# Start-up of the first block: first two weight tiles loaded and split in halves, interleaved early matmuls, moved norm side jobs, and a new order for the first output units

A Trainium2 kernel in raw Bass, reviewed for correctness before it was run.

## The reference

~~~python
import jax, jax.numpy as jnp
from jax import lax
import numpy as np
D_MODEL = 1024
BATCH = 1
SEQ = 2048
DEPTH = 1
DEC_BATCH = 1
DEC_SEQ = 64
PAST_LEN = 1024
CHUNK = 64
N_BRANCH = 4
W_BR = D_MODEL // 2
GMLP_CHUNK = 128
GMLP_HEADS = 4
GMLP_HD = W_BR // GMLP_HEADS
CONV_K = 31
POOL_WINDOWS = (2, 4, 8, 16)
POOL_GROUPS = len(POOL_WINDOWS)
POOL_GD = W_BR // POOL_GROUPS
POOL_STATE = max(POOL_WINDOWS) - 1
SHORT_K = 3
N_PARTS = 12
N_IN = N_PARTS * W_BR + N_BRANCH * D_MODEL
SPLITS = tuple(W_BR * i for i in range(1, N_PARTS + 1))
EPS = 1e-6
kernel_name = 'hybrid_gated_branch_streaming_step'
def rmsnorm(x, g):
    xf = x.astype(jnp.float32)
    r = lax.rsqrt(jnp.mean(xf * xf, axis=-1, keepdims=True) + EPS)
    return (xf * r).astype(x.dtype) * g
def layernorm(x, g, b):
    xf = x.astype(jnp.float32)
    mu = jnp.mean(xf, axis=-1, keepdims=True)
    var = jnp.mean(jnp.square(xf - mu), axis=-1, keepdims=True)
    return ((xf - mu) * lax.rsqrt(var + EPS)).astype(x.dtype) * g + b
def causal_depthwise(ext, w):
    c = ext.shape[-1]
    return lax.conv_general_dilated(ext, w[:, None, :].astype(ext.dtype), window_strides=(1,),
                                    padding='VALID', dimension_numbers=('NWC', 'WIO', 'NWC'),
                                    feature_group_count=c)
def gmlp_spatial(u, v, w_s, b_s):
    bsz, t, _ = v.shape
    ln = min(t, GMLP_CHUNK)
    n = t // ln
    mask = jnp.tril(jnp.ones((ln, ln), v.dtype))
    w = w_s[:, :ln, :ln] * mask
    vc = v.reshape(bsz, n, ln, GMLP_HEADS, GMLP_HD)
    mixed = jnp.einsum('hts,bnshc->bnthc', w, vc) + b_s[:, :ln].T[None, None, :, :, None]
    return u * mixed.reshape(bsz, t, W_BR)
def multiscale_pool(ext, start_pos, pool_w, pool_scale):
    bsz = ext.shape[0]
    t = ext.shape[1] - POOL_STATE
    xf = ext.astype(jnp.float32)
    cs = jnp.concatenate([jnp.zeros_like(xf[:, :1]), jnp.cumsum(xf, axis=1)], axis=1)
    pos = start_pos + jnp.arange(t)
    x_tok = xf[:, POOL_STATE:]
    outs = []
    for g, w in enumerate(POOL_WINDOWS):
        sl = slice(g * POOL_GD, (g + 1) * POOL_GD)
        hi = cs[:, POOL_STATE + 1:, sl]
        lo = cs[:, POOL_STATE + 1 - w:POOL_STATE + 1 - w + t, sl]
        cnt = jnp.minimum(pos + 1, w).astype(jnp.float32)[None, :, None]
        outs.append((hi - lo) / cnt - x_tok[:, :, sl])
    p = jnp.stack(outs, axis=2).astype(ext.dtype)
    p = jnp.einsum('btgc,gcd->btgd', p, pool_w).reshape(bsz, t, W_BR)
    return p * pool_scale
def trunk(x, conv_states, pool_states, short_states, start_pos, g_pre, g_post, w_in, b_gate,
          ln_v_g, ln_v_b, w_s, b_s, conv_b_w, conv_b_bias, ln_b_g, ln_b_b, pool_w, pool_scale,
          conv_d_w, w_branch, w_out):
    bsz, t, _ = x.shape
    new_conv, new_pool, new_short, v_rows = [], [], [], []
    for l in range(DEPTH):
        h = rmsnorm(x, g_pre[l])
        proj = h @ w_in[l]
        (a_u, a_v, a_z, b_a, b_b, b_z, c_x, c_z, d_b, d_c, d_x, d_z,
         gate_logits) = jnp.split(proj, SPLITS, axis=-1)
        v_n = layernorm(a_v, ln_v_g[l], ln_v_b[l])
        out_a = gmlp_spatial(a_u, v_n, w_s[l], b_s[l]) * jax.nn.silu(a_z)
        glu = b_a * jax.nn.sigmoid(b_b)
        ext_b = jnp.concatenate([conv_states[l], glu], axis=1)
        cb = causal_depthwise(ext_b, conv_b_w[l]) + conv_b_bias[l]
        out_b = jax.nn.silu(layernorm(cb, ln_b_g[l], ln_b_b[l])) * jax.nn.silu(b_z)
        ext_c = jnp.concatenate([pool_states[l], c_x], axis=1)
        out_c = multiscale_pool(ext_c, start_pos, pool_w[l], pool_scale[l]) * jax.nn.silu(c_z)
        ext_d = jnp.concatenate([short_states[l], d_c * d_x], axis=1)
        out_d = d_b * causal_depthwise(ext_d, conv_d_w[l]) * jax.nn.silu(d_z)
        gates = jax.nn.sigmoid(gate_logits + b_gate[l]).reshape(bsz, t, N_BRANCH, D_MODEL)
        merged = gates[:, :, 0] * (out_a @ w_branch[l, 0])
        merged = merged + gates[:, :, 1] * (out_b @ w_branch[l, 1])
        merged = merged + gates[:, :, 2] * (out_c @ w_branch[l, 2])
        merged = merged + gates[:, :, 3] * (out_d @ w_branch[l, 3])
        y = merged @ w_out[l]
        x = x + rmsnorm(y, g_post[l])
        new_conv.append(ext_b[:, -(CONV_K - 1):])
        new_pool.append(ext_c[:, -POOL_STATE:])
        new_short.append(ext_d[:, -(SHORT_K - 1):])
        v_rows.append(v_n)
    return x, jnp.stack(new_conv), jnp.stack(new_pool), jnp.stack(new_short), jnp.stack(v_rows)
def setup_inputs(seed: int = 0) -> dict:
    key = jax.random.key(seed)
    ks = jax.random.split(key, 22)
    n = jax.random.normal
    f32 = jnp.float32
    return {
        'x_prompt': n(ks[0], (BATCH, SEQ, D_MODEL), f32),
        'x_sample': n(ks[1], (DEC_BATCH, DEC_SEQ, D_MODEL), f32),
        'state_conformer_conv': 0.5 * n(ks[2], (DEPTH, DEC_BATCH, CONV_K - 1, W_BR), f32),
        'state_pool': n(ks[3], (DEPTH, DEC_BATCH, POOL_STATE, W_BR), f32),
        'state_short_conv': 0.5 * n(ks[4], (DEPTH, DEC_BATCH, SHORT_K - 1, W_BR), f32),
        'g_pre': 1.0 + 0.05 * n(ks[5], (DEPTH, D_MODEL), f32),
        'g_post': 1.0 + 0.05 * n(ks[6], (DEPTH, D_MODEL), f32),
        'w_in': n(ks[7], (DEPTH, D_MODEL, N_IN), f32) * D_MODEL ** -0.5,
        'b_gate': 0.02 * n(ks[8], (DEPTH, N_BRANCH * D_MODEL), f32),
        'ln_v_g': 1.0 + 0.05 * n(ks[9], (DEPTH, W_BR), f32),
        'ln_v_b': 0.02 * n(ks[10], (DEPTH, W_BR), f32),
        'w_s': n(ks[11], (DEPTH, GMLP_HEADS, GMLP_CHUNK, GMLP_CHUNK), f32) * GMLP_CHUNK ** -0.5,
        'b_s': 1.0 + 0.1 * n(ks[12], (DEPTH, GMLP_HEADS, GMLP_CHUNK), f32),
        'conv_b_w': n(ks[13], (DEPTH, CONV_K, W_BR), f32) * CONV_K ** -0.5,
        'conv_b_bias': 0.02 * n(ks[14], (DEPTH, W_BR), f32),
        'ln_b_g': 1.0 + 0.05 * n(ks[15], (DEPTH, W_BR), f32),
        'ln_b_b': 0.02 * n(ks[16], (DEPTH, W_BR), f32),
        'pool_w': n(ks[17], (DEPTH, POOL_GROUPS, POOL_GD, POOL_GD), f32) * POOL_GD ** -0.5,
        'pool_scale': 1.0 + 0.1 * n(ks[18], (DEPTH, W_BR), f32),
        'conv_d_w': n(ks[19], (DEPTH, SHORT_K, W_BR), f32) * SHORT_K ** -0.5,
        'w_branch': n(ks[20], (DEPTH, N_BRANCH, W_BR, D_MODEL), f32) * W_BR ** -0.5,
        'w_out': n(ks[21], (DEPTH, D_MODEL, D_MODEL), f32) * D_MODEL ** -0.5,
    }
def reference(x_prompt, x_sample, state_conformer_conv, state_pool, state_short_conv, g_pre, g_post,
              w_in, b_gate, ln_v_g, ln_v_b, w_s, b_s, conv_b_w, conv_b_bias, ln_b_g, ln_b_b,
              pool_w, pool_scale, conv_d_w, w_branch, w_out):
    assert x_sample.shape[1] <= CHUNK
    weights = (g_pre, g_post, w_in, b_gate, ln_v_g, ln_v_b, w_s, b_s, conv_b_w, conv_b_bias,
               ln_b_g, ln_b_b, pool_w, pool_scale, conv_d_w, w_branch, w_out)
    bp = x_prompt.shape[0]
    dt = x_prompt.dtype
    zc = jnp.zeros((DEPTH, bp, CONV_K - 1, W_BR), dt)
    zp = jnp.zeros((DEPTH, bp, POOL_STATE, W_BR), dt)
    zs = jnp.zeros((DEPTH, bp, SHORT_K - 1, W_BR), dt)
    y_prompt, conv_p, pool_p, short_p, _ = trunk(x_prompt, zc, zp, zs, 0, *weights)
    y_sample, conv_s, pool_s, short_s, v_s = trunk(x_sample, state_conformer_conv, state_pool,
                                                   state_short_conv, PAST_LEN, *weights)
    return (y_prompt, y_sample, conv_p, pool_p, short_p, conv_s, pool_s, short_s, v_s)
_drawn_inputs = setup_inputs
def setup_inputs(seed=0):
    import zlib
    import numpy as np
    out = dict(_drawn_inputs(seed))
    spreads = {}
    factors = {'state_short_conv': 8.768,
     'b_gate': 8.0,
     'ln_v_b': 2.725,
     'conv_b_bias': 6.788,
     'ln_b_g': 3.954,
     'ln_b_b': 23.286,
     'state_pool': 3.302,
     'pool_scale': 3.015,
     'b_s': 3.374}
    for name, (base, spread) in spreads.items():
        noise = np.random.default_rng([zlib.crc32(name.encode()), seed]).standard_normal(out[name].shape)
        drawn = base * np.exp(spread * noise) if base else spread * noise
        out[name] = __import__('jax').numpy.asarray(drawn.astype(out[name].dtype))
    for name, factor in factors.items():
        out[name] = (out[name] * factor).astype(out[name].dtype)
    return out
~~~

## The kernel before

This version passed the check below.

Parts that the change does not touch are left out, as marked.

~~~python
import concourse.bass as bass
from concourse import mybir
F32 = mybir.dt.float32
F32R = mybir.dt.float32r
ALU = mybir.AluOpType
ACT = mybir.ActivationFunctionType
P = 128
DM = 1024
WB = 512
SEQ = 2048
DEC = 64
KT = DM // P
CT = WB // P
CK = 31
CH = CK - 1
PH = 15
SH = 2
EPS = 1e-6
BLK = 512
TPB = BLK // P
NBLK = SEQ // BLK
WMAX = BLK + DEC
RING = 4
AHEAD = RING - 1
SECTIONS = [("B", 8), ("V", 4), ("C", 8), ("M", 8), ("G0", 16), ("D", 16), ("G1", 16),
            ("G2", 12), ("Z", 4), ("G2b", 4), ("G3", 16), ("O", 8)]
GATED = {"G0": (0, 0), "G1": (1, 0), "G2": (2, 0), "G2b": (2, 6), "G3": (3, 0)}
# ... lines 28 to 33 left out
UPB, MAIN = _u, _m
NU = UPB * NBLK
SEVEN = [("G0", 3), ("D", 8), ("G1", 4), ("G2", 4), ("Z", 2), ("G3", 4)]
PAIRS = [(n, q) for n, c in SEVEN for q in range(c)]
PAIR_TILE = [MAIN0["G2b"] if (n, q) == ("G2", 3) else MAIN0[n] + 2 * (q + (n == "G0")) for n, q in PAIRS]
PAIR_CHUNK = [0]
for _n, _q in PAIRS:
    PAIR_CHUNK.append(PAIR_CHUNK[-1] + (9 if _n[0] == "G" else 7))
NPAIR = len(PAIRS)
NCHUNK = PAIR_CHUNK[-1]
SEVEN_AT = UNIT0["G0"] + 4
SEVEN_UNITS = UNIT0["O"] - SEVEN_AT
SEVEN_SIGS = 42
CHUNKS = 8
TOK = 2
N1 = WMAX - TOK * P
TURN = (NCHUNK - 1) % CHUNKS // 2 + 1
SUM_AT = [0, 2, 4, 6, 8, 10, 12, 14, 16, 18, 20, 24, 26]
A_U, A_V, A_Z, B_A, B_B, B_Z, C_X, C_Z, D_B, D_C, D_X, D_Z = range(12)
BRANCHES = [2, 0, 3, 1]
OUTBUF = [0, 1, 0, 1]
COLS = {}
# ... lines 56 to 61 left out
NCOLS = _o
# ... lines 63 to 81 left out
SIDE = side_jobs()
def build(nc, x_t, x_rows, w_main, w_branch, cols, rows, bs_rows, ws_t, mask_t, pool_w, ident_in,
# ... lines 84 to 112 left out
    s_parts = nc.dram_tensor("s_parts", (NPAIR, P, 2, 4 * WB), F32).ap()
    split_main = nc.dram_tensor("split_main", (MAIN, P, 2, DM), F32).ap()
    split_branch = nc.dram_tensor("split_branch", (4 * KT, P, 2, WB), F32).ap()
    GL = CH + BLK + CH + DEC
# ... lines 117 to 121 left out
    EL = PH + BLK + PH + DEC + 2
# ... lines 123 to 180 left out
        t_lo[t] = sb(f"t_lo{t}", [P, CT, WMAX // 2], F32R, addr=t_at[2 * n + 1])
        t_sum[t] = sb(f"t_sum{t}", [P, CT, WMAX // 2], addr=t_at[2 * n + 1])
    assert at[0] <= nc.sbuf_usable_end, (at[0], nc.sbuf_usable_end)
    acc = nc.alloc_psum_tensor("acc", [P, 2, 2, 512], F32).ap()
    side = nc.alloc_psum_tensor("side", [P, 2, 1024], F32).ap()
    sem = nc.alloc_semaphore
    w_landed = [sem(f"w_landed{s}") for s in range(RING)]
    w_hi_done, w_lo_done = sem("w_hi_done"), sem("w_lo_done")
    first_loaded = sem("first_loaded")
    ones_set, xg_hi_done, xg_ready = sem("ones_set"), sem("xg_hi_done"), sem("xg_ready")
    pre_ready, raw_sig_ready = sem("pre_ready"), sem("raw_sig_ready")
    split_stored = [sem(f"split_stored{s}") for s in range(RING)]
    const_loaded, const_ready, halo_zeroed = sem("const_loaded"), sem("const_ready"), sem("halo_zeroed")
    acc_done = sem("acc_done")
    acc_free = [sem(f"acc_free{s}") for s in range(2)]
    side_done, side_free = sem("side_done"), sem("side_free")
    z_sig_ready, sig_used = sem("z_sig_ready"), sem("sig_used")
    cpy_used, ext_used = sem("cpy_used"), sem("ext_used")
    vn_ready, pooled_ready, sums_ready = sem("vn_ready"), sem("pooled_ready"), sem("sums_ready")
# ... lines 200 to 247 left out
    def side_pieces(j):
        return [(0, BLK), (BLK, DEC)] if j == NBLK - 1 else [(0, BLK)]
    def c1(name, i=0):
        return col[:, bass.ds(COLS[name] + i, 1)]
    def f(ap):
        return ap.bitcast(F32)
    EARLY = 6
    def xg_hi(k):
        return out_hi[k // CT][:, k % CT, 0:BLK]
    def xg_lo(k):
        return out_lo[k // CT][:, k % CT, 0:BLK]
    def raw(u):
        return cb[:, u, 0:BLK] if u < CT else zc[u - CT][:, 0:BLK]
    HALF = WMAX // 2
    c11, c12 = zc[0][:, 0:HALF], zc[0][:, HALF:WMAX]
    c21, c22 = zc[1][:, 0:HALF], zc[1][:, HALF:WMAX]
    def banks(p):
        if PAIRS[p][0] == "D" and PAIRS[p][1] % 2:
            return [side[:, n // 2, n % 2 * 512:n % 2 * 512 + HALF] for n in range(4)]
# ... lines 267 to 287 left out
    END_TILES = [(0, P), (P, P), (2 * P, N1 - 2 * P)]
# ... lines 289 to 291 left out
    Y_GROUPS = [(0, CT), (CT, KT)]
# ... lines 293 to 296 left out
    def out_bank(j, n):
# ... lines 298 to 300 left out
        return side[:, (k + n // 2) % 2, n % 2 * 512:n % 2 * 512 + 512]
    def load_x(eng, j):
        for b in range(KT // 2):
            eng.dma_start(xr[:, 2 * b:2 * b + 2, 0:width(j)],
                          x_t[:, 2 * b:2 * b + 2, j * BLK:j * BLK + width(j)]).then_inc(x_loaded[b], 16)
    def each(eng, start, end, body):
        if end - start == 1:
# ... lines 308 to 314 left out
    def _(sp):
        def raw_load(u, r, src, n):
            if not isinstance(u, int) or u >= RING:
                sp.wait_ge(w_lo_done, u - RING + 1)
            sp.dma_start(w_raw[r % RING][:, 0:n], src).then_inc(w_landed[r % RING], 16)
        def split_store(u, r, dst, n):
            sp.wait_ge(w_lo_done, u + 1)
            sp.dma_start(dst, f(w_pair[r % RING])[:, :, 0:n]).then_inc(split_stored[r % RING], 16)
        def split_load(u, r, src, n):
            sp.wait_ge(acc_done, u - RING + 1)
            sp.dma_start(f(w_pair[r % RING])[:, :, 0:n], src).then_inc(w_landed[r % RING], 16)
        def raw_rows(m):
            return w_main[bass.ds(m, 1), :, :].rearrange("o p n -> (o p) n")
        def raw_branch_rows(m):
            return w_branch[bass.ds(m, 1), :, :].rearrange("o p n -> (o p) n")
        def split_rows(m):
            return split_main[bass.ds(m, 1), :, :, :].rearrange("o p a n -> (o p) a n")
        def split_branch_rows(m):
            return split_branch[bass.ds(m, 1), :, :, :].rearrange("o p a n -> (o p) a n")
        raw_load(0, 0, raw_rows(MAIN0["B"]), DM)
        load_x(sp, 0)
        for name, count in SECTIONS:
            u0 = UNIT0[name]
            prev = [n for n, _ in SECTIONS][max(0, [n for n, _ in SECTIONS].index(name) - 1)]
            def store_before(u, r, i):
                if i > 0 or not isinstance(i, int):
                    owner, m0 = name, i * 4 - 4
                elif name == "B":
                    return
                else:
# ... lines 345 to 347 left out
                    if r % 2 == 0:
                        split_store(u - RING, r, split_rows(MAIN0[owner] + m), DM)
                    else:
                        split_store(u - RING, r, split_branch_rows(GATED[owner][0] * KT + GATED[owner][1] + m), WB)
                else:
                    split_store(u - RING, r, split_rows(MAIN0[owner] + m0 + r), DM)
            def body(i):
                for r in range(4):
                    u = u0 + i * 4 + r
                    if isinstance(u, int) and u == 0:
                        continue
                    if name[0] == "G" and r % 2:
                        raw_load(u, r, raw_branch_rows(GATED[name][0] * KT + GATED[name][1] + i * 2 + r // 2), WB)
                    elif name[0] == "G":
                        raw_load(u, r, raw_rows(MAIN0[name] + i * 2 + r // 2), DM)
                    else:
                        raw_load(u, r, raw_rows(MAIN0[name] + i * 4 + r), DM)
                    store_before(u, r, i)
            body(0)
            if name == "B":
                for dst, src in [(bs_bc[:, :, :], bs_rows.partition_broadcast(P)),
                                 (ws[:, :, :], ws_t), (tmp[:, 0:P], mask_t), (poolw[:, :, :], pool_w),
                                 (smp_g[:, :, :], st_conv), (smp_c[:, :, :], st_pool), (smp_d[:, :, :], st_short)]:
                    sp.dma_start(dst, src).then_inc(const_loaded, 16)
            if count > 4:
                each(sp, 1, count // 4, body)
        for r in range(4):
            split_store(UPB - 4 + r, r, split_rows(MAIN - 4 + r), DM)
        for r in range(4):
            sp.wait_ge(split_stored[r], 16 * (UPB // RING))
        def s_load(q):
            if q == 0:
                sp.wait_ge(w_lo_done, UPB)
            else:
                sp.wait_ge(s_stored, 32 * q)
            for t in range(2):
                sp.dma_start(w_raw[t][:, :], raw_rows(PAIR_TILE[q] + t)).then_inc(s_loaded, 16)
        def s_store(q):
            sp.wait_ge(s_lo_done, 2 * q + 2)
            for n, part in enumerate((s_hi, s_lo)):
                sp.dma_start(s_parts[q, :, n, :], f(part)).then_inc(s_stored, 16)
        def load_chunk(n, src):
            if n >= CHUNKS:
                sp.wait_ge(chunk_done, n - CHUNKS + 1)
            else:
                sp.wait_ge(acc_done, (NBLK - 1) * UPB + SEVEN_AT - RING + n // 2 + 1)
            sp.dma_start(f(chunk[n % CHUNKS]), src).then_inc(chunk_landed[n % CHUNKS], 16)
        def load_pair(p):
            g, (name, q) = PAIR_TILE[p], PAIRS[p]
# ... lines 397 to 401 left out
            for c, src in enumerate(srcs):
                load_chunk(PAIR_CHUNK[p] + c, src)
        def last_chunk(slot):
            return max(n for n in range(NCHUNK) if n % CHUNKS // 2 == slot)
        for j in range(1, NBLK):
            for name, count in SECTIONS:
# ... lines 408 to 429 left out
                if j == NBLK - 1 and name == "G0":
                    sp.wait_ge(s_stored, 32 * NPAIR)
                    for p in range(NPAIR):
                        load_pair(p)
        for m in (0, 1, 4, 2, 5, 3, 6, 7):
            if m < RING:
                slot = (m + TURN) % RING
                sp.wait_ge(chunk_done, last_chunk(slot) + 1)
                sp.dma_start(f(w_near)[:, slot, :, :], split_rows(MAIN0["O"] + m)).then_inc(w_landed[slot], 16)
            else:
                sp.wait_ge(chunk_done, PAIR_CHUNK[NPAIR - 1] + 6)
                sp.dma_start(f(w_far)[:, m - RING, :, :], split_rows(MAIN0["O"] + m)).then_inc(far_landed[m - RING], 16)
        for t in range(TOK):
            for hf in range(2):
                sp.wait_ge(tok_ready, 2 * t + hf + 1)
                sp.dma_start(y_rows[(NBLK - 1) * BLK + t * P:(NBLK - 1) * BLK + (t + 1) * P, hf * WB:(hf + 1) * WB], y_g[:, t, hf * WB:(hf + 1) * WB]).then_inc(tok_stored, 16)
        sp.wait_ge(tok_stored, 32 * TOK)
    @blk.gpsimd
    def _(pool):
        def lo(u, r, n, first=False):
            pool.wait_ge(w_hi_done, u + 1)
            s = r % RING
            pool.tensor_tensor(w_lo[s][:, 0:n], w_raw[s][:, 0:n], f(w_hi[s])[:, 0:n],
                               ALU.subtract).then_inc(w_lo_done, 1)
        def tick(u, r, like):
            if not isinstance(u, int) or u + AHEAD < UPB:
                lo(u + AHEAD, r + AHEAD, unit_tiles(like + AHEAD) * P)
        def s_pair_sums(q):
# ... lines 458 to 469 left out
            for t in range(2):
                pool.wait_ge(s_hi_done, 2 * q + t + 1)
                pool.tensor_tensor(s_lo[:, t * DM:(t + 1) * DM], w_raw[2 + t][:, :], f(s_hi)[:, t * DM:(t + 1) * DM],
                                   ALU.subtract).then_inc(s_lo_done, 1)
        powers = [0]
        def power(n, rows=P):
            powers[0] += 1
            pool.wait_ge(msq_ready, powers[0])
# ... lines 478 to 482 left out
        pool.memset(halo_d[:, :, :], 0.0)
        pool.drain().then_inc(halo_zeroed, 1)
        pool.wait_ge(halo_zeroed, 1)
        def h_part(j, k):
            pool.wait_ge(h_hi_done, j * KT + k + 1)
            w = width(j)
            pool.tensor_tensor(h_lo[:, k, 0:w], xr[:, k, 0:w], f(h_hi)[:, k, 0:w], ALU.subtract).then_inc(h_ready, 1)
        pool.wait_ge(w_lo_done, 2)
        lo(2, 2, DM)
        power(TPB + 1)
        for j in range(NBLK):
            last = j == NBLK - 1
            for name, count in SECTIONS:
                u0 = j * UPB + UNIT0[name]
                def body(i, like=0):
                    for r in range(4):
                        tick(u0 + i * 4 + r, r, u0 + like * 4 + r)
                n = count // 4
                q0 = (j - 1) * len(SUM_AT)
                if name in ("B", "V") and 0 < j < NBLK - 1:
                    s_pair_sums(q0 + (name == "V"))
                if name in ("B", "C", "O"):
                    for r in range(count):
                        if j == 0:
                            tick(u0 + r, r, u0 + r)
                            if name == "B" and 2 <= r < 6:
                                h_part(0, 2 * (r - 2))
                        if name == "B" and j and r == 1:
                            power(TPB + 1)
                        if name == "C" and r == 1:
                            power(n=TPB)
                        if name == "C" and r == 3 and last:
                            power(1, DEC)
                        if name == "O" and not last:
                            h_part(j + 1, r)
# ... lines 518 to 549 left out
    def _(act):
        def hi(u, r, n, first=False):
            s = r % RING
            act.wait_ge(w_landed[s], (u // RING + 1) * 16 if isinstance(u, int) else u)
            act.activation(w_hi[s][:, 0:n], w_raw[s][:, 0:n], ACT.Copy).then_inc(w_hi_done, 1)
        def tick(j, u, r, like):
            if j or isinstance(u, int) and u + AHEAD >= UPB:
# ... lines 557 to 559 left out
            if not isinstance(u, int) or u >= 1:
                act.wait_ge(acc_done, u)
            stored = (u - r) * (16 // RING) + (r + AHEAD) // RING * 16
            if not isinstance(u, int) or stored:
                act.wait_ge(split_stored[s], stored)
            act.wait_ge(w_landed[s], (u - r) * (16 // RING) + ((r + AHEAD) // RING + 1) * 16)
            act.activation(w_hi[s][:, 0:n], w_raw[s][:, 0:n], ACT.Copy).then_inc(w_hi_done, 1)
        def done(u):
            act.wait_ge(acc_done, u + 1)
        def s_cast(j, it, r):
            q, phase = s_pair(j, it)
            if phase == 0 and r == 0:
                act.wait_ge(s_summed, q + 1)
                for t in range(2):
                    act.activation(s_hi[:, t * DM:(t + 1) * DM], w_raw[2 + t][:, :], ACT.Copy).then_inc(s_hi_done, 1)
        def t_cast(t):
            act.wait_ge(t_summed, t)
            act.activation(t_hi[t][:, :, :], t_sum[t][:, :, :], ACT.Copy).then_inc(t_hi_done, 1)
        def copy_p1(p):
            if p and PAIRS[p - 1][0] in "DZ":
# ... lines 580 to 582 left out
            act.wait_ge(chunk_done, PAIR_CHUNK[p] + 1)
            act.activation(c22, banks(p)[0], ACT.Copy).then_inc(p1_copied, 1)
        def ln_sigmoid(c):
            act.wait_ge(ln_ready, (NBLK - 1) * CT + c + 1)
            if c >= 2:
                act.wait_ge(ln_used, c - 1)
            act.activation(ext[c % 2][:, 0:WMAX], cb[:, c, :], ACT.Sigmoid,
                           bias=c1("ln_b", c), scale=c1("ln_g", c)).then_inc(lnsig_ready, 1)
        def seven_pairs():
            for p, (name, q) in enumerate(PAIRS):
# ... lines 593 to 614 left out
        def sigmoid_and_copy(j, u, r, q, par, bias=0.0):
            sigmoid(j, u, r, q, par, z_sig_ready, bias)
            act.activation(tv(zc[par], j), accv(r % 2, j), ACT.Copy).then_inc(acc_free[r % 2], 1)
        def load_x_rows(j):
            act.dma_start(x_nat[:, :, :], x_rows[j * BLK:(j + 1) * BLK, :].rearrange("(t p) c -> p t c", p=P)
# ... lines 620 to 631 left out
            act.dma_start(rows_view(y_rows, j * TPB + a // 2, 2), x_nat[:, a // 2:b // 2, :]).then_inc(y_stored, 16)
        def h_part(j, k):
            act.wait_ge(xs_ready, j * KT + k + 1)
            w = width(j)
            act.activation(h_hi[:, k, 0:w], xr[:, k, 0:w], ACT.Copy).then_inc(h_hi_done, 1)
        for dst, src in [(col[:, :], cols), (ident[:, :], ident_in)]:
            act.dma_start(dst, src).then_inc(first_loaded, 16)
        act.wait_ge(halo_zeroed, 1)
        act.activation(halo_g[:, 0, :], halo_g[:, 0, :], ACT.Square)
        hi(0, 0, DM)
        act.wait_ge(first_loaded, 32)
        for k in range(KT):
            act.wait_ge(x_loaded[k // 2], 16)
            act.activation(xg_hi(k), xr[:, k, 0:BLK], ACT.Copy, scale=c1("g_pre", k)).then_inc(xg_hi_done, 1)
        hi(1, 1, DM)
        for k in range(KT):
            act.activation(merged[:, k, 0:BLK], xr[:, k, 0:BLK], ACT.Square).then_inc(sq_ready, 1)
            if k == 3:
                hi(2, 2, DM)
        def raw_sigmoid(c):
            act.wait_ge(pre_ready, c + 1)
            if c >= 2:
                act.wait_ge(sig_used, c - 1)
            act.activation(sig[c % 2][:, 0:BLK], raw(2 * c), ACT.Sigmoid).then_inc(raw_sig_ready, 1)
        for j in range(NBLK):
            last = j == NBLK - 1
            ub = j * UPB
            q0 = j * 64
            u0 = ub + UNIT0["B"]
            for r in range(8):
                u = u0 + r
                tick(j, u, r, u)
                if j == 0 and r < EARLY:
                    done(u)
                    act.activation(raw(u), acc[:, r % 2, 0, :], ACT.Copy).then_inc(acc_free[r % 2], 1)
                    for k in {2: (0, 1), 3: (2, 3, 4, 5), 4: (6, 7)}.get(r, ()):
                        h_part(0, k)
                    if r == EARLY - 1:
                        for c in range(EARLY // 2):
                            raw_sigmoid(c)
                elif r % 2 == 0:
                    sigmoid(j, u, r, q0 + r // 2, (r // 2) % 2, acc_free[r % 2])
                if j and r == 0:
                    act.wait_ge(h_ready, h_count(j, KT))
                    load_xres(j - 1)
# ... lines 677 to 684 left out
            for r in range(4):
# ... lines 686 to 688 left out
                if last and r == 3:
                    act.activation(v_smp[0:DEC, :], acc[0:DEC, 1, 0, :], ACT.Copy).then_inc(acc_free[1], 1)
                else:
                    act.drain().then_inc(acc_free[r % 2], 1)
            u0 = ub + UNIT0["C"]
            for r in range(8):
# ... lines 695 to 697 left out
                if r % 4 < 2:
# ... lines 699 to 702 left out
                    for n, (t0, m, c0, b, a0) in enumerate(pcs):
                        ins = act.activation(ext[c % 2][:, c0:c0 + m], acc[:, r % 2, b, a0:a0 + m], ACT.Copy)
                    ins.then_inc(acc_free[r % 2], 1)
                else:
                    sigmoid_and_copy(j, u, r, q0 + 4 + c, c % 2)
                s_cast(j, (UNIT0["C"] + r) // 4, r % 4)
            u0 = ub + UNIT0["M"]
            for r in range(8):
# ... lines 711 to 713 left out
                if r % 2 == 0:
                    done(u)
                    if j * 8 + c >= 2:
                        act.wait_ge(cpy_used, j * 8 + c - 1)
                    act.activation(tv(cpy[c % 2], j), accv(0, j), ACT.Copy).then_inc(acc_free[0], 1)
                else:
                    sigmoid_and_copy(j, u, r, q0 + 8 + c, c % 2)
# ... lines 721 to 822 left out
            for n in range(KT):
                out_done(n)
                act.activation(y_nat[:, n // 2, n % 2 * WB:(n % 2 + 1) * WB], out_bank(j, n), ACT.Copy).then_inc(o_taken, 1)
                if n in (1, 3):
                    act.drain().then_inc(acc_free[n // 2], KT // 2)
        j = NBLK - 1
        for g in range(2):
# ... lines 830 to 835 left out
    def _(dve):
        msqs = [0]
        def rstd_sum(j, k, half=False):
            full, rest = (2, N1 - 2 * P) if half else (TPB, DEC)
            dve.wait_ge(side_done, k + 1)
# ... lines 841 to 847 left out
            dve.drain().then_inc(side_free, 1)
        def rstd_diag(j, half=False, split=True):
            dve.wait_ge(rstd_ready, msqs[0])
            n = len(END_TILES) if half else n_tok(j)
# ... lines 852 to 861 left out
            ins.then_inc(diag_ready, 1)
        def rstd_rows(j, k, half=False, split=True):
            rstd_sum(j, k, half)
            rstd_diag(j, half, split)
# ... lines 866 to 881 left out
        def ready_at(s, half):
            dve.wait_ge(acc_free[s], half + 1)
        def result(j, buf, c, semaphore=None, before=None):
            w = width(j)
# ... lines 886 to 890 left out
            else:
                dve.drain()
            dve.tensor_tensor(lo, tmp[:, 0:w], f(hi), ALU.subtract).then_inc(res_ready, 1)
        def conv_step(j, t):
            dve.drain()
# ... lines 896 to 899 left out
                    if isinstance(t, int) and t == 0:
                        dve.tensor_scalar(dst, src, c1("conv_w", c * CK), c1("conv_bias", c), ALU.mult, ALU.add)
                    else:
                        dve.scalar_tensor_tensor(dst, src, c1("conv_w", c * CK + t), dst, ALU.mult, ALU.add)
        dve.memset(f(ones)[:, :], 1.0)
        dve.drain().then_inc(ones_set, 1)
        dve.memset(mean_dm[:, :], 1.0 / DM)
        dve.memset(mean_wb[:, :], 1.0 / WB)
        dve.memset(msq[:, :], 1.0)
        def w_low(u):
            dve.wait_ge(w_hi_done, u + 1)
            dve.tensor_tensor(w_lo[u][:, :], w_raw[u][:, :], f(w_hi[u]), ALU.subtract).then_inc(w_lo_done, 1)
        w_low(0)
        dve.wait_ge(first_loaded, 32)
        for k in range(KT):
            dve.wait_ge(xg_hi_done, k + 1)
            dve.scalar_tensor_tensor(xg_lo(k), xr[:, k, 0:BLK], c1("g_pre", k), f(xg_hi(k)),
                                     ALU.mult, ALU.subtract).then_inc(xg_ready, 1)
        w_low(1)
        for k in range(1, KT):
            dve.wait_ge(sq_ready, k + 1)
            dve.drain()
            dve.tensor_tensor(sq_x[:, 0:BLK], merged[:, 0, 0:BLK] if k == 1 else sq_x[:, 0:BLK],
                              merged[:, k, 0:BLK], ALU.add)
        dve.drain().then_inc(sumsq_ready, 1)
        rstd_rows(0, SIDE["H", 0], split=False)
        dve.wait_ge(const_loaded, 16 * 7)
        dve.tensor_tensor(ws[:, :, :], ws[:, :, :], tmp[:, 0:P].unsqueeze(1).to_broadcast([P, CT, P]), ALU.mult)
        dve.tensor_copy(poolw_hi[:, :, :], poolw[:, :, :])
        dve.drain()
        dve.tensor_tensor(poolw_lo[:, :, :], poolw[:, :, :], f(poolw_hi)[:, :, :], ALU.subtract)
        dve.wait_ge(halo_zeroed, 1)
        dve.drain().then_inc(const_ready, 1)
        row0 = side[:, (SIDE["H", 0] + 1) % 2, 0:BLK]
        dve.wait_ge(side_done, SIDE["H", 0] + 2)
        def h_odd(k):
            dve.wait_ge(h_hi_done, k + 1)
            dve.tensor_tensor(h_lo[:, k, 0:BLK], xr[:, k, 0:BLK], f(h_hi)[:, k, 0:BLK],
                              ALU.subtract).then_inc(h_odd_ready, 1)
        for k in range(KT):
            x_scaled(0, k, SIDE["H", 0] + 1)
            if k >= 3 and k % 2:
                h_odd(k - 2)
        h_odd(KT - 1)
        for j in range(NBLK):
            last = j == NBLK - 1
            ub = j * UPB
            w = width(j)
            dve.wait_ge(acc_done, ub + 2)
            dve.drain()
            dve.tensor_copy(glu[:, :, 0:CH], halo_g[:, :, :])
            if last:
                dve.tensor_copy(glu[:, :, CH + BLK:2 * CH + BLK], smp_g[:, :, :])
            for c in range(CT):
                u = ub + UNIT0["B"] + 2 * c
                if j == 0 and 2 * c < EARLY:
                    for s in range(2):
                        dve.wait_ge(acc_free[s], c + 1)
                    dve.drain()
                    dve.tensor_tensor(raw(u), raw(u), row0, ALU.mult).then_inc(pre_ready, 1)
# ... lines 960 to 973 left out
                ready_at(0, u // 2)
                dve.wait_ge(acc_done, u + 2)
                for t0, m, c0, b, a0 in pieces(j, CH):
                    ins = dve.tensor_tensor(glu[:, c, c0:c0 + m], acc[:, 1, b, a0:a0 + m],
                                            sig[c % 2][:, t0:t0 + m], ALU.mult)
                ins.then_inc(acc_free[1], 1)
                dve.drain().then_inc(sig_used, 1)
                if j:
# ... lines 982 to 992 left out
            for t in range(8 if last else 4):
                conv_step(j, t)
            dve.wait_ge(acc_done, ub + UNIT0["V"] + CT)
            for t in range(TPB):
                dve.bn_stats(stats[:, t, :], v_tile(t))
# ... lines 998 to 1520 left out
    def _(pe):
        skipped = [0]
        def weights_ready(j, u, slot):
            if j == 0:
                pe.wait_ge(w_lo_done, u + 1)
            else:
                pe.wait_ge(w_landed[slot], (u - slot - skipped[0]) * (16 // RING) + 16)
        def run_unit(j, u, half, r, rhs_hi, rhs_lo, nk, per_k=None):
            s, slot = r % 2, r % RING
            if not isinstance(half, int) or half >= 1:
                pe.wait_ge(acc_free[s], half)
            weights_ready(j, u, slot)
            for k in range(nk):
# ... lines 1534 to 1536 left out
                for n, (wt, mv_) in enumerate([(w_hi, rhs_hi), (w_hi, rhs_lo), (w_lo, rhs_hi)]):
                    for b, (t0, m) in enumerate(tiles(j)):
                        ins = pe.matmul(acc[:, s, b, 0:m], wt[slot][:, wk], mv_[:, k, t0:t0 + m],
                                        start=(k == 0 and n == 0), stop=(k == nk - 1 and n == 2))
            ins.then_inc(acc_done, 1)
        def section(j, name, start, end, body):
            u0 = j * UPB + UNIT0[name]
# ... lines 1544 to 1559 left out
        diags = [0]
        def row_job(j, k, split=True):
            slot_free(k)
            diags[0] += 1
# ... lines 1564 to 1597 left out
            sum_job(j, k, src, mean_dm[:, 0:1])
        def h_wait(j, k):
            if j == 0 and k % 2:
                pe.wait_ge(h_odd_ready, k // 2 + 1)
            elif j == 0:
                pe.wait_ge(h_ready, k // 2 + 1)
            else:
                pe.wait_ge(h_ready, h_count(j, k + 1))
        pe.wait_ge(ones_set, 1)
        for n in range(20):
            if n == 12:
                pe.wait_ge(w_hi_done, 1)
            pe.matmul(side[:, 1, 0:P], f(ones)[:, :], f(ones)[:, :], start=True, stop=True)
        def early_unit(u):
            s, slot = u % 2, u % RING
            if u >= 2:
                pe.wait_ge(acc_free[s], u // 2)
            weights_ready(0, u, slot)
            for k in range(KT):
                if u == 0:
                    pe.wait_ge(xg_ready, k + 1)
                if u == 2 and k == KT // 2:
                    square_job(0, SIDE["H", 0], sq_x)
                if u == 3 and k == KT // 2:
                    row_job(0, SIDE["H", 0] + 1, split=False)
                for n, (wt, mv_) in enumerate([(w_hi, xg_hi), (w_hi, xg_lo), (w_lo, xg_hi)]):
                    ins = pe.matmul(acc[:, s, 0, 0:BLK], wt[slot][:, k * P:(k + 1) * P], mv_(k),
                                    start=(k == 0 and n == 0), stop=(k == KT - 1 and n == 2))
            ins.then_inc(acc_done, 1)
        for j in range(NBLK):
            last = j == NBLK - 1
            w = width(j)
            ub = j * UPB
            for r in range(8):
                u = ub + r
                if j == 0 and r < EARLY:
                    early_unit(u)
                else:
                    run_unit(j, u, u // 2, r, h_hi, h_lo, KT,
                             (lambda k: h_wait(j, k)) if r == (0 if j else EARLY) else None)
                if j == 0 and r == 3:
                    pe.wait_ge(const_ready, 1)
                    k = SIDE["K", 0]
                    slot_free(k)
                    pe.matmul(side[:, k % 2, 0:CT * P], f(ones)[:, :], ws[:, :, :].rearrange("p c t -> p (c t)"),
                              start=True, stop=True).then_inc(side_done, 1)
            uv = ub + UNIT0["V"]
            pe.wait_ge(side_free, SIDE["P", j])
            if j:
                pe.wait_ge(o_taken, KT * j)
            for r in range(4):
# ... lines 1649 to 1655 left out
                if last:
                    if r == 0:
                        pe.wait_ge(acc_free[1], uv // 2)
                    for n, (k, c0, ht, wt) in enumerate(passes):
                        ins = pe.matmul(acc[0:DEC, 1, 0, :], ht[:, k, BLK:WMAX], wt[r][:, c0:c0 + WB],
                                        start=(r == 0 and n == 0), stop=(r == 3 and n == 5))
                ins.then_inc(acc_done, 1)
            def p_job(c):
                k = SIDE["P", j] + c
# ... lines 1665 to 1740 left out
            def seven_pairs():
# ... lines 1742 to 1744 left out
                for p, (name, q) in enumerate(PAIRS):
# ... lines 1746 to 1761 left out
                    if p == 0:
                        pe.wait_ge(acc_free[1], u0 // 2)
                        pe.wait_ge(t_lo_done, 2)
                    elif same:
# ... lines 1766 to 1823 left out
            def rhs_k(parts, k):
                return parts[k // CT][:, k % CT, :]
            def out_weights(u, k):
                if not last:
                    weights_ready(j, u + k, k % RING)
                    return w_pair[k % RING]
                if k < RING:
                    slot = (k + TURN) % RING
                    pe.wait_ge(w_landed[slot], (u - skipped[0]) * (16 // RING) + 16)
                    return w_near[:, slot, :, :]
                pe.wait_ge(far_landed[k % RING], 16)
                return w_far[:, k % RING, :, :]
            def bank_free(u, n):
                if n % 2 == 0 and n < CT:
                    pe.wait_ge(acc_free[n // 2], u // 2)
                elif n % 2 == 0 and last:
                    pe.wait_ge(pair_used, 2 * NPAIR - 1 + (n - CT) // 2)
                elif n % 2 == 0:
                    pe.wait_ge(side_free, SIDE["P", j + 1] - 1 + (n - CT) // 2)
            def out_unit(u, k):
                wt = out_weights(u, k)
                pe.wait_ge(merge_ready, j * KT + k + 1)
                for n in (0, 1, 3, 4, 5, 2, 6, 7) if k == 0 and not last else range(KT):
                    if k == 0:
                        bank_free(u, n)
                    bank = out_bank(j, n)
                    for c, (part, parts) in enumerate([(0, merged_hi), (0, merged_lo), (1, merged_hi)]):
                        act_part = rhs_k(parts, k)
                        if last:
                            ins = pe.matmul(bank[:, 0:N1], wt[:, part, n * P:(n + 1) * P], act_part[:, TOK * P:WMAX],
                                            start=(k == 0 and c == 0), stop=(k == KT - 1 and c == 2))
                        else:
                            ins = pe.matmul(bank, act_part[:, n // 2 * P:(n // 2 + 1) * P],
                                            wt[:, part, n % 2 * WB:(n % 2 + 1) * WB],
                                            start=(k == 0 and c == 0), stop=(k == KT - 1 and c == 2))
                    if k == KT - 1 and n < KT - 1:
                        ins.then_inc(o_done, 1)
                ins.then_inc(acc_done, 1)
            def tok_tile(t, jobs=()):
                jobs = dict(jobs)
                pe.wait_ge(acc_free[t], NU // 2)
                for hf in range(2):
                    for k in range(KT):
                        wt = w_near[:, (k + TURN) % RING, :, :] if k < RING else w_far[:, k % RING, :, :]
                        if (hf, k) in jobs:
                            jobs[hf, k]()
                        for c, (part, parts) in enumerate([(0, merged_hi), (0, merged_lo), (1, merged_hi)]):
                            ins = pe.matmul(acc[:, t, hf, :], rhs_k(parts, k)[:, t * P:(t + 1) * P],
                                            wt[:, part, hf * WB:(hf + 1) * WB],
                                            start=(k == 0 and c == 0), stop=(k == KT - 1 and c == 2))
                    ins.then_inc(acc_done, 1)
            for k in range(KT):
                out_unit(ub + UNIT0["O"], k)
        k0 = SIDE["Y", NBLK]
        tok_tile(0, {(1, 0): lambda: end_sum_job(k0), (1, 6): lambda: end_row_job(k0 + 1)})
        tok_tile(1)
    block.__exit__(None, None, None)
_OUTS = [("y_t", (P, KT, N1)), ("y_rows", (SEQ - BLK + TOK * P, DM)), ("conv_p", (P, CT, CH)), ("pool_p", (P, CT, PH)),
         ("short_p", (P, CT, SH)), ("conv_s", (P, CT, CH)), ("pool_s", (P, CT, PH)), ("short_s", (P, CT, SH)),
         ("v_s", (DEC, WB))]
def kernel(x_prompt, x_sample, state_conformer_conv, state_pool, state_short_conv, g_pre, g_post, w_in,
           b_gate, ln_v_g, ln_v_b, w_s, b_s, conv_b_w, conv_b_bias, ln_b_g, ln_b_b, pool_w, pool_scale,
# ... lines 1886 to 1939 left out
    for name, a in arrays.items():
        a = np.ascontiguousarray(a)
        ins[f"in_{name}"] = a
        args.append(nc.dram_tensor(f"in_{name}", a.shape, mybir.dt.from_np(a.dtype), kind="ExternalInput").ap())
    for name, shape in _OUTS:
        args.append(nc.dram_tensor(f"out_{name}", shape, F32, kind="ExternalOutput").ap())
# ... lines 1946 to 1955 left out
~~~

## The change

The change shortens the cold start. The first two weight tiles and the first x tiles arrive in halves, so PE can begin units 0 and 1 on the first four k-slices while the rest is still loading. The sum-of-squares and row-scale side jobs move one unit later, and constant preparation on the vector engine moves ahead of the norm, so PE does not stall on them. In the output section the first two k-steps run their six early-free banks first and take the last two banks afterwards.

~~~diff
--- before.py
+++ after.py
@@ -186,8 +186,10 @@
     sem = nc.alloc_semaphore
     w_landed = [sem(f"w_landed{s}") for s in range(RING)]
     w_hi_done, w_lo_done = sem("w_hi_done"), sem("w_lo_done")
     first_loaded = sem("first_loaded")
+    w_first_landed = [sem(f"w_first_landed{s}") for s in range(2)]
+    w_first_hi, w_first_lo, x_first_loaded = sem("w_first_hi"), sem("w_first_lo"), sem("x_first_loaded")
     ones_set, xg_hi_done, xg_ready = sem("ones_set"), sem("xg_hi_done"), sem("xg_ready")
     pre_ready, raw_sig_ready = sem("pre_ready"), sem("raw_sig_ready")
     split_stored = [sem(f"split_stored{s}") for s in range(RING)]
     const_loaded, const_ready, halo_zeroed = sem("const_loaded"), sem("const_ready"), sem("halo_zeroed")
@@ -330,10 +332,23 @@
         def split_rows(m):
             return split_main[bass.ds(m, 1), :, :, :].rearrange("o p a n -> (o p) a n")
         def split_branch_rows(m):
             return split_branch[bass.ds(m, 1), :, :, :].rearrange("o p a n -> (o p) a n")
-        raw_load(0, 0, raw_rows(MAIN0["B"]), DM)
-        load_x(sp, 0)
+        def first_half(u):
+            sp.dma_start(w_raw[u][:, 0:WB], raw_rows(MAIN0["B"] + u)[:, 0:WB]).then_inc(w_first_landed[u], 16)
+        def second_half(u):
+            sp.dma_start(w_raw[u][:, WB:DM], raw_rows(MAIN0["B"] + u)[:, WB:DM]).then_inc(w_landed[u], 16)
+        def x_pair(b):
+            sp.dma_start(xr[:, 2 * b:2 * b + 2, 0:BLK], x_t[:, 2 * b:2 * b + 2, 0:BLK]).then_inc(x_loaded[b], 16)
+        first_half(0)
+        sp.dma_start(xr[:, 0, 0:BLK], x_t[:, 0, 0:BLK]).then_inc(x_first_loaded, 16)
+        first_half(1)
+        sp.dma_start(xr[:, 1, 0:BLK], x_t[:, 1, 0:BLK]).then_inc(x_loaded[0], 16)
+        x_pair(1)
+        second_half(0)
+        x_pair(2)
+        second_half(1)
+        x_pair(3)
         for name, count in SECTIONS:
             u0 = UNIT0[name]
             prev = [n for n, _ in SECTIONS][max(0, [n for n, _ in SECTIONS].index(name) - 1)]
             def store_before(u, r, i):
@@ -353,9 +368,9 @@
                     split_store(u - RING, r, split_rows(MAIN0[owner] + m0 + r), DM)
             def body(i):
                 for r in range(4):
                     u = u0 + i * 4 + r
-                    if isinstance(u, int) and u == 0:
+                    if isinstance(u, int) and u < 2:
                         continue
                     if name[0] == "G" and r % 2:
                         raw_load(u, r, raw_branch_rows(GATED[name][0] * KT + GATED[name][1] + i * 2 + r // 2), WB)
                     elif name[0] == "G":
@@ -488,9 +503,8 @@
             w = width(j)
             pool.tensor_tensor(h_lo[:, k, 0:w], xr[:, k, 0:w], f(h_hi)[:, k, 0:w], ALU.subtract).then_inc(h_ready, 1)
         pool.wait_ge(w_lo_done, 2)
         lo(2, 2, DM)
-        power(TPB + 1)
         for j in range(NBLK):
             last = j == NBLK - 1
             for name, count in SECTIONS:
                 u0 = j * UPB + UNIT0[name]
@@ -504,8 +518,10 @@
                 if name in ("B", "C", "O"):
                     for r in range(count):
                         if j == 0:
                             tick(u0 + r, r, u0 + r)
+                            if name == "B" and r == 1:
+                                power(TPB + 1)
                             if name == "B" and 2 <= r < 6:
                                 h_part(0, 2 * (r - 2))
                         if name == "B" and j and r == 1:
                             power(TPB + 1)
@@ -637,18 +653,37 @@
         for dst, src in [(col[:, :], cols), (ident[:, :], ident_in)]:
             act.dma_start(dst, src).then_inc(first_loaded, 16)
         act.wait_ge(halo_zeroed, 1)
         act.activation(halo_g[:, 0, :], halo_g[:, 0, :], ACT.Square)
-        hi(0, 0, DM)
+        def half_hi(u):
+            act.wait_ge(w_first_landed[u], 16)
+            act.activation(w_hi[u][:, 0:WB], w_raw[u][:, 0:WB], ACT.Copy).then_inc(w_first_hi, 1)
+        def rest_hi(u):
+            act.wait_ge(w_landed[u], 16)
+            act.activation(w_hi[u][:, WB:DM], w_raw[u][:, WB:DM], ACT.Copy).then_inc(w_hi_done, 1)
+        def x_hi(k):
+            if k == 0:
+                act.wait_ge(x_first_loaded, 16)
+            else:
+                act.wait_ge(x_loaded[k // 2], 16)
+            act.activation(xg_hi(k), xr[:, k, 0:BLK], ACT.Copy, scale=c1("g_pre", k)).then_inc(xg_hi_done, 1)
+        def x_square(k):
+            act.activation(merged[:, k, 0:BLK], xr[:, k, 0:BLK], ACT.Square).then_inc(sq_ready, 1)
+        half_hi(0)
         act.wait_ge(first_loaded, 32)
-        for k in range(KT):
-            act.wait_ge(x_loaded[k // 2], 16)
-            act.activation(xg_hi(k), xr[:, k, 0:BLK], ACT.Copy, scale=c1("g_pre", k)).then_inc(xg_hi_done, 1)
-        hi(1, 1, DM)
-        for k in range(KT):
-            act.activation(merged[:, k, 0:BLK], xr[:, k, 0:BLK], ACT.Square).then_inc(sq_ready, 1)
-            if k == 3:
-                hi(2, 2, DM)
+        x_hi(0)
+        half_hi(1)
+        for k in (1, 2, 3):
+            x_hi(k)
+        rest_hi(0)
+        x_hi(4)
+        x_hi(5)
+        rest_hi(1)
+        x_hi(6)
+        x_hi(7)
+        hi(2, 2, DM)
+        for k in range(CT):
+            x_square(k)
         def raw_sigmoid(c):
             act.wait_ge(pre_ready, c + 1)
             if c >= 2:
                 act.wait_ge(sig_used, c - 1)
@@ -663,8 +698,11 @@
                 tick(j, u, r, u)
                 if j == 0 and r < EARLY:
                     done(u)
                     act.activation(raw(u), acc[:, r % 2, 0, :], ACT.Copy).then_inc(acc_free[r % 2], 1)
+                    if r == 0:
+                        for k in range(CT, KT):
+                            x_square(k)
                     for k in {2: (0, 1), 3: (2, 3, 4, 5), 4: (6, 7)}.get(r, ()):
                         h_part(0, k)
                     if r == EARLY - 1:
                         for c in range(EARLY // 2):
@@ -905,32 +943,46 @@
         dve.drain().then_inc(ones_set, 1)
         dve.memset(mean_dm[:, :], 1.0 / DM)
         dve.memset(mean_wb[:, :], 1.0 / WB)
         dve.memset(msq[:, :], 1.0)
-        def w_low(u):
+        def half_lo(u):
+            dve.wait_ge(w_first_hi, u + 1)
+            dve.tensor_tensor(w_lo[u][:, 0:WB], w_raw[u][:, 0:WB], f(w_hi[u])[:, 0:WB],
+                              ALU.subtract).then_inc(w_first_lo, 1)
+        def rest_lo(u):
             dve.wait_ge(w_hi_done, u + 1)
-            dve.tensor_tensor(w_lo[u][:, :], w_raw[u][:, :], f(w_hi[u]), ALU.subtract).then_inc(w_lo_done, 1)
-        w_low(0)
-        dve.wait_ge(first_loaded, 32)
-        for k in range(KT):
+            dve.tensor_tensor(w_lo[u][:, WB:DM], w_raw[u][:, WB:DM], f(w_hi[u])[:, WB:DM],
+                              ALU.subtract).then_inc(w_lo_done, 1)
+        def x_lo(k):
             dve.wait_ge(xg_hi_done, k + 1)
             dve.scalar_tensor_tensor(xg_lo(k), xr[:, k, 0:BLK], c1("g_pre", k), f(xg_hi(k)),
                                      ALU.mult, ALU.subtract).then_inc(xg_ready, 1)
-        w_low(1)
+        half_lo(0)
+        dve.wait_ge(first_loaded, 32)
+        x_lo(0)
+        half_lo(1)
+        for k in (1, 2, 3):
+            x_lo(k)
+        rest_lo(0)
+        x_lo(4)
+        x_lo(5)
+        rest_lo(1)
+        x_lo(6)
+        x_lo(7)
         for k in range(1, KT):
             dve.wait_ge(sq_ready, k + 1)
             dve.drain()
             dve.tensor_tensor(sq_x[:, 0:BLK], merged[:, 0, 0:BLK] if k == 1 else sq_x[:, 0:BLK],
                               merged[:, k, 0:BLK], ALU.add)
         dve.drain().then_inc(sumsq_ready, 1)
-        rstd_rows(0, SIDE["H", 0], split=False)
         dve.wait_ge(const_loaded, 16 * 7)
         dve.tensor_tensor(ws[:, :, :], ws[:, :, :], tmp[:, 0:P].unsqueeze(1).to_broadcast([P, CT, P]), ALU.mult)
         dve.tensor_copy(poolw_hi[:, :, :], poolw[:, :, :])
         dve.drain()
         dve.tensor_tensor(poolw_lo[:, :, :], poolw[:, :, :], f(poolw_hi)[:, :, :], ALU.subtract)
         dve.wait_ge(halo_zeroed, 1)
         dve.drain().then_inc(const_ready, 1)
+        rstd_rows(0, SIDE["H", 0], split=False)
         row0 = side[:, (SIDE["H", 0] + 1) % 2, 0:BLK]
         dve.wait_ge(side_done, SIDE["H", 0] + 2)
         def h_odd(k):
             dve.wait_ge(h_hi_done, k + 1)
@@ -1603,34 +1655,47 @@
                 pe.wait_ge(h_ready, k // 2 + 1)
             else:
                 pe.wait_ge(h_ready, h_count(j, k + 1))
         pe.wait_ge(ones_set, 1)
-        for n in range(20):
+        for n in range(16):
             if n == 12:
-                pe.wait_ge(w_hi_done, 1)
+                pe.wait_ge(w_first_hi, 1)
             pe.matmul(side[:, 1, 0:P], f(ones)[:, :], f(ones)[:, :], start=True, stop=True)
-        def early_unit(u):
+        def early_step(u, k):
             s, slot = u % 2, u % RING
-            if u >= 2:
-                pe.wait_ge(acc_free[s], u // 2)
-            weights_ready(0, u, slot)
-            for k in range(KT):
+            for n, (wt, mv_) in enumerate([(w_hi, xg_hi), (w_hi, xg_lo), (w_lo, xg_hi)]):
+                ins = pe.matmul(acc[:, s, 0, 0:BLK], wt[slot][:, k * P:(k + 1) * P], mv_(k),
+                                start=(k == 0 and n == 0), stop=(k == KT - 1 and n == 2))
+            if k == KT - 1:
+                ins.then_inc(acc_done, 1)
+        def first_units():
+            for u, k in ([(u, k) for k in range(CT) for u in range(2)]
+                         + [(u, k) for u in range(2) for k in range(CT, KT)]):
                 if u == 0:
                     pe.wait_ge(xg_ready, k + 1)
-                if u == 2 and k == KT // 2:
+                if k == 0:
+                    pe.wait_ge(w_first_lo, u + 1)
+                if k == CT:
+                    weights_ready(0, u, u)
+                early_step(u, k)
+        def early_unit(u):
+            pe.wait_ge(acc_free[u % 2], u // 2)
+            weights_ready(0, u, u % RING)
+            for k in range(KT):
+                if u == 3 and k == 2:
                     square_job(0, SIDE["H", 0], sq_x)
-                if u == 3 and k == KT // 2:
+                if u == 4 and k == 2:
                     row_job(0, SIDE["H", 0] + 1, split=False)
-                for n, (wt, mv_) in enumerate([(w_hi, xg_hi), (w_hi, xg_lo), (w_lo, xg_hi)]):
-                    ins = pe.matmul(acc[:, s, 0, 0:BLK], wt[slot][:, k * P:(k + 1) * P], mv_(k),
-                                    start=(k == 0 and n == 0), stop=(k == KT - 1 and n == 2))
-            ins.then_inc(acc_done, 1)
+                early_step(u, k)
+        first_units()
         for j in range(NBLK):
             last = j == NBLK - 1
             w = width(j)
             ub = j * UPB
             for r in range(8):
                 u = ub + r
+                if j == 0 and r < 2:
+                    continue
                 if j == 0 and r < EARLY:
                     early_unit(u)
                 else:
                     run_unit(j, u, u // 2, r, h_hi, h_lo, KT,
@@ -1839,12 +1904,10 @@
                 elif n % 2 == 0 and last:
                     pe.wait_ge(pair_used, 2 * NPAIR - 1 + (n - CT) // 2)
                 elif n % 2 == 0:
                     pe.wait_ge(side_free, SIDE["P", j + 1] - 1 + (n - CT) // 2)
-            def out_unit(u, k):
-                wt = out_weights(u, k)
-                pe.wait_ge(merge_ready, j * KT + k + 1)
-                for n in (0, 1, 3, 4, 5, 2, 6, 7) if k == 0 and not last else range(KT):
+            def out_step(u, k, banks, wt):
+                for n in banks:
                     if k == 0:
                         bank_free(u, n)
                     bank = out_bank(j, n)
                     for c, (part, parts) in enumerate([(0, merged_hi), (0, merged_lo), (1, merged_hi)]):
@@ -1857,9 +1920,24 @@
                                             wt[:, part, n % 2 * WB:(n % 2 + 1) * WB],
                                             start=(k == 0 and c == 0), stop=(k == KT - 1 and c == 2))
                     if k == KT - 1 and n < KT - 1:
                         ins.then_inc(o_done, 1)
-                ins.then_inc(acc_done, 1)
+                if banks[-1] == KT - 1:
+                    ins.then_inc(acc_done, 1)
+            def out_unit(u, k):
+                wt = out_weights(u, k)
+                pe.wait_ge(merge_ready, j * KT + k + 1)
+                out_step(u, k, range(KT), wt)
+            def out_first(u):
+                near = (0, 1, 3, 4, 5, 2)
+                w0 = out_weights(u, 0)
+                pe.wait_ge(merge_ready, j * KT + 1)
+                out_step(u, 0, near, w0)
+                w1 = out_weights(u, 1)
+                pe.wait_ge(merge_ready, j * KT + 2)
+                out_step(u, 1, near, w1)
+                out_step(u, 0, (6, 7), w0)
+                out_step(u, 1, (6, 7), w1)
             def tok_tile(t, jobs=()):
                 jobs = dict(jobs)
                 pe.wait_ge(acc_free[t], NU // 2)
                 for hf in range(2):
@@ -1871,10 +1949,16 @@
                             ins = pe.matmul(acc[:, t, hf, :], rhs_k(parts, k)[:, t * P:(t + 1) * P],
                                             wt[:, part, hf * WB:(hf + 1) * WB],
                                             start=(k == 0 and c == 0), stop=(k == KT - 1 and c == 2))
                     ins.then_inc(acc_done, 1)
-            for k in range(KT):
-                out_unit(ub + UNIT0["O"], k)
+            u0 = ub + UNIT0["O"]
+            if last:
+                for k in range(KT):
+                    out_unit(u0, k)
+            else:
+                out_first(u0)
+                for k in range(2, KT):
+                    out_unit(u0, k)
         k0 = SIDE["Y", NBLK]
         tok_tile(0, {(1, 0): lambda: end_sum_job(k0), (1, 6): lambda: end_row_job(k0 + 1)})
         tok_tile(1)
     block.__exit__(None, None, None)
~~~

## The check

The check is the build for the chip, then a run in the instruction-level simulator with its race detector on. The run must end, and the outputs must be finite and agree with the reference within bounds. The ways it can end:

A. it passes
B. a data race: two accesses to the same memory (SBUF, PSUM or DRAM) that nothing orders, a PSUM bank conflict among them
C. a semaphore race: a wait that different increments can meet, or an increment or clear that is not ordered with a wait and can change what the wait sees
D. deadlock or hang: instructions wait on each other for ever, whether the build finds the cycle, the simulator stops, or the run times out
E. NaN or inf turns up in an output or on the way
F. wrong values: finite, but they differ from the reference by more than the check allows
G. a read of memory that was never written or still holds another tile's data, or an access out of bounds
H. the build refuses the kernel: no space, an operand or instruction that the hardware rules do not allow, or a check of the builder such as low-precision accumulation
I. the chip stops the program with an error

## The review, before the run

**Split loads.** `second_half(u)` still gives `w_landed[0]` and `w_landed[1]` their 16, so later counts hold. `x_loaded[0]` gets its 16 from slice 1, and slice 0 has `x_first_loaded`. The skip `u < 2` also skips `store_before`, which returns anyway for section B at i = 0. Safe.

**w_hi / w_lo.** `rest_hi` and `rest_lo` carry the `w_hi_done` and `w_lo_done` increments. Each follows its first half in program order on the same engine. `raw_load(4)` waits for `w_lo_done` 1 and `split_store(0)` for 1, so both halves are finished. Pool starts only after `pool.wait_ge(w_lo_done, 2)`. Safe.

**first_units.** Units 0 and 1 accumulate in different banks, `acc[:, 0, 0]` and `acc[:, 1, 0]`. `w_first_lo` guards k = 0 and `weights_ready` guards k = 4. The unit 0 stream waits for `xg_ready` k + 1 before unit 1 uses the same k. `acc_done` reaches 1 and then 2 in unit order. Safe.

**Squares.** `x_square(4..7)` follows `done(0)`. From DVE, unit 0 needs only work that comes before its `sq_ready` loop, so there is no cycle.

**Progress.** PE unit 4 needs `acc_free[0]` 2, which ACT gives at r = 2 before its `h_part` waits. It also needs `w_lo_done` 5, and Pool runs `lo(4)` before the moved `power`. The row job's diagonal therefore can arrive. No deadlock found.

**Side jobs (least trusted).** `side_done` is one counter. DVE takes it as a job number: `rstd_sum` waits for k + 1 and row0 waits for `dve.wait_ge(side_done, SIDE["H", 0] + 2)`.

The old PE order was the square job in unit 2, the row job in unit 3, then job K after unit 3. Nothing earlier increments the counter, and the square wait must be met before the row job can run. So `SIDE["H", 0]` is 0, the row job is 1 and K is 2.

The new order is the square job at `u == 3 and k == 2`, and the row job at `u == 4 and k == 2`. Job K did not move. It is still under `if j == 0 and r == 3`, now between the other two. The increments become square 1, K 2, row 3.

K is not held back. `const_ready` is now raised before `rstd_rows`. Its slot, `k % 2` = 0, is released by the drain in `rstd_sum`. The body of `slot_free` is not shown, but two slots imply a wait for `side_free` 1.

K's increment therefore meets DVE's wait for 2. DVE goes on to `x_scaled(0, k, SIDE["H", 0] + 1)`, which reads `side[:, 1, 0:BLK]`. PE has only the first two k-steps of unit 4 behind it, or is just starting the row job. The row matmuls write those same bytes, and no semaphore orders that write against the DVE read. `diag_ready` orders the row job only after the diagonal, not before or after the DVE reads.

The Trainium skill's "PSUM — Partial Sum Buffer" warns that a PE write and a VectorE read in one bank and quadrant collide. Columns 128 to 511 of that slot also hold nothing yet, since the warm-up matmuls wrote only `0:P`. The early read can bring NaN as well. The unordered pair of accesses is the fault itself.

**Output section.** `out_first` keeps the bank order of the old k = 0 step, with n = 3 before n = 2. It increments `acc_done` once per k, because only the `(6, 7)` calls have `banks[-1] == KT - 1`. `start` still falls at k = 0 for every bank, ahead of k = 1. `o_done` is untouched. Safe.

**Numerics and build.** Operands and dtypes are unchanged, and the slices are plain halves. No concern.

Chances: A 0.08, B 0.63, C 0.03, D 0.05, E 0.09, F 0.03, G 0.07, H 0.01, I 0.01.

Forecast: B

## The result

The version read memory that it had not written, or went out of bounds.

~~~text
RuntimeError: Attempt to read data for psum tensor side (id: 2) accessed memory that's partially uninitialized
~~~

## The repair

A later version passed the same check. Against the failing version:

~~~diff
--- before.py
+++ after.py
@@ -1694,19 +1694,19 @@
             for r in range(8):
                 u = ub + r
                 if j == 0 and r < 2:
                     continue
                 if j == 0 and r < EARLY:
                     early_unit(u)
                 else:
                     run_unit(j, u, u // 2, r, h_hi, h_lo, KT,
                              (lambda k: h_wait(j, k)) if r == (0 if j else EARLY) else None)
-                if j == 0 and r == 3:
+                if j == 0 and r == 4:
                     pe.wait_ge(const_ready, 1)
                     k = SIDE["K", 0]
                     slot_free(k)
                     pe.matmul(side[:, k % 2, 0:CT * P], f(ones)[:, :], ws[:, :, :].rearrange("p c t -> p (c t)"),
                               start=True, stop=True).then_inc(side_done, 1)
             uv = ub + UNIT0["V"]
             pe.wait_ge(side_free, SIDE["P", j])
             if j:
                 pe.wait_ge(o_taken, KT * j)
~~~

## Why

**The counter.** `side_done` is one semaphore that counts finished side jobs. The vector engine uses it as a job number. `rstd_sum` waits with `dve.wait_ge(side_done, k + 1)`, and the row scale is awaited with `dve.wait_ge(side_done, SIDE["H", 0] + 2)`. A wait for k + 1 means that job k is done only if job k is among the first k + 1 jobs that PE issues; for all such waits to hold, PE must issue the jobs in numbered order.

**The numbers.** `SIDE` itself is not printed, but the version that passed pins the first two. There the square job came inside unit 2 and the row job inside unit 3. The K job followed under `if j == 0 and r == 3`. The DVE wait on the square job had to be met before the row job could get its diagonal. So `SIDE["H", 0]` is 0, the row job is 1, and K, which comes third, is taken as 2.

**The change.** It moves the square job to `if u == 3 and k == 2` and the row job to `if u == 4 and k == 2`. K stays after r = 3, so PE now issues square, K, row. The counter reads 1, 2, 3 in that order, and its value 2 now means K is done.

**The events.**
1. The square job lifts `side_done` to 1. `rstd_sum` reads the sums and its drain increments `side_free`.
2. K needs `const_ready`, which the change raises before `rstd_rows`, and a free slot. It runs after unit 3 and lifts the counter to 2.
3. DVE issues the diagonal and reaches its wait for 2. K meets that wait, either already or as soon as it finishes.
4. `row0` is `side[:, (SIDE["H", 0] + 1) % 2, 0:BLK]`, which is `side[:, 1, 0:512]`. DVE goes on to `x_scaled(0, k, SIDE["H", 0] + 1)` and later to `raw(u)` times `row0`.
5. The row job has not yet written that slot. It waits for the diagonal and for six matmuls of unit 4 (two k-steps of three).

The printed writers of that slot before this point are the warm-up matmuls into `side[:, 1, 0:P]`. Columns 0 to 127 are written and 128 to 511 are not. That fits "partially uninitialized" on tensor `side`. It also fits K being in slot 0, since K in slot 1 would have written all 512 columns.

**The repair.** Its one changed line replaces `r == 3` with `r == 4`. K now follows unit 4, which contains the row job. The order is square, row, K again, so only the row job can raise the counter to 2. Every printed wait again names the job it was written for. This is a cure: the read is now ordered behind the write, with no dummy initialisation. Moving K later blocks nothing, because DVE raises `const_ready` and releases the square job's slot before it waits for the row.

The split loads, the interleaved first units, the moved `power`, the moved constant preparation and `out_first` stay as they were in the version that passes. None of them had to change for the check to pass.

**Not settled.** The message names the tensor but neither the instruction nor the slot. The bodies of `x_scaled`, `row_job` and `slot_free` are not printed, so `x_scaled` as the first reader is inferred from order. Whether the race detector would also have objected had those columns been written is not run.

## On a chip

Yes: `side_done` at 2 would equally release DVE too early, so it could scale by whatever the slot held and give wrong values with no uninitialised-memory check to stop it. If its read overlapped the row job's matmul, the Trainium skill's "PSUM — Partial Sum Buffer" says a TensorE write and a VectorE read in one bank and quadrant raise a collision error and return wrong data. This rests on the code and that page; no chip run is shown.

## The review in hindsight

The review named the cause and chose another letter. It listed the increments in issue order, "square 1, K 2, row 3", and set them against the row wait for 2. That step found the fault, and the one-line repair confirms it.

The letter was lost at "The unordered pair of accesses is the fault itself." The sentences before it already held the answer: "Columns 128 to 511 of that slot also hold nothing yet". What was not worked out is which of the two accesses comes first, and so which check objects first. DVE is released when K finishes or when the diagonal is out, while PE still has to run six matmuls of unit 4 or start the row job on that diagonal.

So the read can reach the slot before the row write, and it covers columns that no printed line had written. An objection to the read itself then comes before any clash with a later write. "The early read can bring NaN as well" treated this as a side effect and left G at 0.07.

## What to carry to other kernels

When one semaphore counts jobs of several kinds and waiters use job numbers, moving a job in the issue order can change what a count means. After such a move, list the increments in the new issue order and check each wait's number against the job it names. Then ask what the released reader finds: if the awaited write would have been the first to fill the buffer, the early read can show up in the simulator as uninitialised memory, even though the cause is a miscounted wait.
